# A change to a kernel

A Trainium2 kernel in raw Bass. Each change is traced through the code before it is run; then its result is given, and at the end why.

## The inputs

From the reference program:

~~~python
D_MODEL = 1024
BATCH = 1
SEQ = 512
DEPTH = 2
GRID_W = 64
CTX_LEN = 256
N_MIXERS = 2
N_HEADS = 16
HEAD_DIM = D_MODEL // N_HEADS
NA_KH = 8
NA_KW = 16
SWA_KV_HEADS = 4
SWA_GROUP = N_HEADS // SWA_KV_HEADS
SWA_WINDOW = 128
SWA_BLOCK = 128
D_FF = 4 * D_MODEL
ROPE_BASE = 10000.0
NORM_EPS = 1e-6
NEG_INF = -1e30
N_NA_LAYERS = (DEPTH + 1) // 2
N_SWA_LAYERS = DEPTH // 2
EPS = 1e-6
DA_HEADS = 8
DA_QK_DIM = 64
DA_V_DIM = 2 * DA_QK_DIM
DA_WIDTH = DA_HEADS * DA_V_DIM
Q_BLOCK = 128
ML_HEADS = 4
ML_QK_DIM = 128
ML_V_DIM = 256
ML_WIDTH = ML_HEADS * ML_V_DIM
ML_CHUNK = 128
CONV_WIDTH = 4
SG_GROUPS = 8
SG_CHUNK = 128
SG_WIDTH = 2 * D_MODEL
SG_GROUP_DIM = SG_WIDTH // SG_GROUPS
EVEN_SIZES = (
    DA_HEADS * 2 * DA_QK_DIM,
    DA_HEADS * 2 * DA_QK_DIM,
    DA_WIDTH,
    DA_WIDTH,
    2 * ML_HEADS * ML_QK_DIM,
    ML_WIDTH,
    ML_HEADS,
    ML_HEADS,
    ML_WIDTH,
    ML_WIDTH,
)
EVEN_IN = sum(EVEN_SIZES)
ODD_SIZES = (SG_WIDTH, SG_WIDTH, SG_WIDTH)
def setup_inputs(seed=0):
    out = dict(first_inputs(seed))
    for name, value in second_inputs(seed + 1).items():
        if name != "x":
            out[name + "_2"] = value
    return out
def setup_inputs(seed=0):
    import zlib
    import numpy as np
    out = dict(_drawn_inputs(seed))
    spreads = {}
    factors = {'g_mix': 8.0,
     'g_mlp': 2.837,
     'na_q_gain': 8.0,
     'na_k_gain': 8.0,
     'na_rpb': 8.0,
     'swa_q_gain': 8.0,
     'swa_k_gain': 8.0,
     'swa_sink': 8.0,
     'l0_b_igate_2': 64.0,
     'l0_conv_b_2': 28.59,
     'l0_lambda_q1_2': 18.622,
     'l0_lambda_k1_2': 3.608,
     'l0_lambda_q2_2': 3.496,
     'l0_lambda_k2_2': 200.0,
     'l1_sg_norm_g_2': 29.44,
     'l0_pre_g_2': 3.869,
     'l0_b_fgate_2': 3.567,
     'l0_da_head_g_2': 8.0,
     'l0_ml_head_g_2': 8.0,
     'l0_post_g_2': 6.79,
     'l1_pre_g_2': 4.105,
     'l1_b_spatial_2': 7.535,
     'l1_post_g_2': 7.058}
    for name, (base, spread) in spreads.items():
        noise = np.random.default_rng([zlib.crc32(name.encode()), seed]).standard_normal(out[name].shape)
        drawn = base * np.exp(spread * noise) if base else spread * noise
        out[name] = __import__('jax').numpy.asarray(drawn.astype(out[name].dtype))
    for name, factor in factors.items():
        out[name] = (out[name] * factor).astype(out[name].dtype)
    return out
~~~

## The kernel

This version passes the check below. Parts that the changes do not touch are left out, as marked.

~~~python
# ... lines 1 to 4 stand in the diff
ALU = mybir.AluOpType
ACT = mybir.ActivationFunctionType
F32 = mybir.dt.float32
F32R = mybir.dt.float32r
AX_X = mybir.AxisListType.X
P = 128
DM = 1024
KT = DM // P
LAT = 512
CTX = 256
TOK = LAT + CTX
# ... lines 16 to 25 left out
CHUNK = 2048
# ... lines 27 to 52 left out
    def __init__(self, sem):
        self.sem, self.base = sem, CREDIT
    def plan(self, before=(), body=(), rounds=0, after=()):
# ... lines 56 to 60 left out
    def at(self, name, i=None, back=0):
        before, body, after = self.parts
        if name in before:
            return self.base + before.index(name) + 1
        if name in after:
            return self.base + len(before) + len(body) * self.rounds + after.index(name) + 1
        const = self.base + len(before) + body.index(name) + 1 - back * len(body)
        return i * len(body) + const
    def so_far(self, i=None):
        before, body, _ = self.parts
# ... lines 71 to 83 left out
        before, body, _ = self.parts
# ... lines 85 to 90 left out
    def __init__(self, logs, order):
        self.logs, self.order = logs, order
        self.names = [g for g, _, _ in order]
# ... lines 94 to 106 left out
def own(eng, log, i=None):
    eng.wait_ge(log.sem, log.so_far(i))
# ... lines 109 to 126 left out
    m.mod = sb("mod", [P, 2, 6, KT, 2])
    m.gsc = sb("gsc", [P, 2, 2, KT, 2])
    m.misc = sb("misc", [P, 8])
    m.ada_in, m.ada_loads = [sem("ada_in0"), sem("ada_in1")], [0, 0]
    m.bank = ctx.enter_context(nc.psum_tensor("bank", [P, 8, 512], F32))
    m.lin = [m.bank[:, 2 * b:2 * b + 2, :].rearrange("p a b -> p (a b)") for b in range(4)]
# ... lines 133 to 135 left out
    m.A, m.D, m.G, m.E = (Steps(sem(x)) for x in
                          ("scalar_steps", "vector_steps", "gpsimd_steps", "tensor_steps"))
# ... lines 138 to 153 left out
def col(m, name):
    a, b = VEC[name]
    return m.vec[:, a:b]
# ... lines 157 to 162 left out
def prefetch_loop(sp, m, rounds, widths, last=0):
# ... lines 164 to 177 left out
def split_hi(act, m, const, mult, i, width=CHUNK):
# ... lines 179 to 186 left out
def split_lo(pool, m, c, s, width=CHUNK):
    pool.wait_ge(m.hi_split, m.s0 + c + 1)
    low_part(pool, m, s, width).then_inc(m.lo_split, 1)
# ... lines 190 to 211 left out
def keep_busy(pe, m, out, n):
    for _ in range(n):
        pe.matmul(out, cst(m, "ones"), m.cst[:, 0:LAT], start=True, stop=True)
def spans(tok):
    return [(0, LAT, 0)] + ([(LAT, TOK, 1)] if tok > LAT else [])
def project(pe, m, out, slot, ncols, c0, tok, width=P, ready=None):
# ... lines 218 to 243 left out
    def __init__(self, m, sq, acc, rstd):
        self.m, self.sq, self.acc, self.rstd, self.n = m, sq, acc, rstd, m.stats_used
        m.stats_used += 1
# ... lines 247 to 250 left out
    def rooted(self):
        return self.m.st_rooted.at(self.n + 1)
# ... lines 253 to 273 left out
        act.activation(self.rstd, out, ACT.Ln, bias=m.misc[:, 0:1], scale=1.0 / DM).then_inc(m.st_logged.sem)
        act.wait_ge(*m.st_logged.at(self.n + 1))
        act.activation(self.rstd, self.rstd, ACT.Exp, scale=-0.5).then_inc(m.st_rooted.sem)
# ... lines 277 to 279 left out
    sq0, sq1, acc, rstd = (m.h[:, 2 * x:2 * x + 2, LAT:TOK] for x in range(4))
# ... lines 281 to 284 left out
    def __init__(self, m, sq, acc, rstd, tok):
        self.m, self.sq, self.acc, self.rstd, self.tok = m, sq, acc, rstd, tok
    def act(self, act, second):
        m, A, D, E, tok = self.m, self.m.A, self.m.D, self.m.E, self.tok
# ... lines 289 to 300 left out
        m, D = self.m, self.m.D
# ... lines 302 to 306 left out
        A, D = self.m.A, self.m.D
# ... lines 308 to 312 left out
class Ahead:
    def __init__(self, m, first, second, slots):
        self.m, self.loads = m, (first, second)
        self.landed_in = [m.shared("ahead_in0"), m.shared("ahead_in1")]
        self.hi, self.lo = m.shared("ahead_hi"), m.shared("ahead_lo")
        for s in range(2):
            m.spent(f"ahead_in{s}", 16 * len(self.loads[s]))
        m.spent("ahead_hi", slots)
        m.spent("ahead_lo", slots)
    def width(self, s):
        return max(cols.stop for cols, *_ in self.loads[s])
    def load(self, sp, s):
        for cols, src, *part in self.loads[s]:
            dst = self.m.raw[:, s, cols]
            if len(src.shape) == 3:
                dst = dst.rearrange("p (k n) -> p k n", k=KT)
            if part:
                dst = dst[:, :, part[0]]
            sp.dma_start(dst, src).then_inc(self.landed_in[s].sem, 16)
# ... lines 332 to 337 left out
    def low_quarter(self, eng, s, x):
# ... lines 339 to 343 left out
        if x == 3:
            ins.then_inc(self.lo.sem)
    def low(self, eng, s):
        m, w = self.m, slice(0, self.width(s))
        eng.wait_ge(*self.hi.at(s + 1))
        low_part(eng, m, s, w.stop).then_inc(self.lo.sem)
def grid(tokens):
    return tokens.rearrange("p (r c) -> p r c", r=GRID_H)
# ... lines 352 to 358 stand in the diff
        self.scaled, self.high, self.low = (m.shared("norm_" + x) for x in ("scaled", "high", "low"))
        for x in ("scaled", "high", "low"):
            m.spent("norm_" + x, len(self.items))
    def ready(self, k, w=0):
        return self.low.at(KT * w + k + 1)
# ... lines 364 to 366 left out
    def act(self, act, first=0, last=None):
# ... lines 368 to 375 left out
    def dve(self, dve):
        m = self.m
        def scale(n):
            k, a, b, w = self.items[n]
            if n >= len(self.tmp):
                dve.wait_ge(*self.low.at(n - len(self.tmp) + 1))
# ... lines 382 to 389 left out
        def low(n):
            k, a, b, w = self.items[n]
            dve.wait_ge(*self.high.at(n + 1))
            if self.shift is None:
                ins = dve.tensor_tensor(m.ul[:, k, a:b], self.place(n), m.uh[:, k, a:b].bitcast(F32), ALU.subtract)
            else:
# ... lines 396 to 401 stand in the diff
                scale(n + 1)
            low(n)
# ... lines 404 to 426 left out
def prologue(nc, m):
    A, D, E = m.A, m.D, m.E
# ... lines 429 to 439 left out
        norm = Norm(m, sb("n_sq", [P, 2, TOK]), sb("n_acc", [P, TOK]), m.rstd, TOK)
# ... lines 441 to 544 left out
class Modulation:
    LAST = N_ADA - 1
    def __init__(self, m, sb):
        self.m = m
        self.ring = sb("ada_ring", [P, 3, CHUNK // 2])
        self.acc = sb("ada_acc", [P, 3, 2, 2 * P])
        self.landed = [Count(m.ada_ring_in[x], 32) for x in range(3)]
        self.step = Count(m.sem("ada_steps"))
# ... lines 553 to 555 left out
    def load(self, sp, h, chunk, part):
        src = self.m.stream[chunk] if isinstance(chunk, int) else self.m.stream[bass.ds(chunk, 1)].rearrange(
            "a p w -> p (a w)")
        w = slice(part * CHUNK // 2, (part + 1) * CHUNK // 2)
        sp.dma_start(self.ring[:, h, :], src[:, w]).then_inc(self.landed[h].sem, 16)
    def done(self, halves):
        return self.step.sem, self.step.base + 8 * halves
    def rows(self, dve, h, place, part, first=0, last=4):
        m, at = self.m, self.step
# ... lines 565 to 584 left out
    def added(self, dve, out, c):
# ... lines 586 to 588 left out
    def biased(self, dve, c):
        l, s, k = mod_at(self.m, c)
        b = col(self.m, "ada_b")[:, 2 * c:2 * c + 2][:, :, None].broadcast_to([P, 2, 2])
        return dve.tensor_tensor(self.m.mod[:, l, s, k, :], self.m.mod[:, l, s, k, :], b, ALU.add)
    def columns(self, pe, out, place):
        for t in range(2):
            for x in range(2):
# ... lines 596 to 602 stand in the diff
    with ExitStack() as ctx:
# ... lines 604 to 610 stand in the diff
            after = Stats(m, (relu[:, 0, 0, :], relu[:, 0, 1, :]), relu[:, 1, 0, :], rstd)
        else:
            after = late_stats(m)
        coming = Ahead(m, first, second, 2)
        square = sb("square", [P, 2, tok])
        hid_h, hid_l = sb("hid_hi", [P, 2, 2, tok], F32R), sb("hid_lo", [P, 2, 2, tok], F32R)
        ada = Modulation(m, sb) if layer == 0 else None
# ... lines 618 to 636 left out
        else:
            D.plan(up_dve("a") + up_dve("b"), down("x", "e_") + up_dve("c") + down("y", "e_") + up_dve("d"),
                   rounds, down("v", "e_") + down("w", "e_"))
# ... lines 640 to 648 stand in the diff
                        sp.wait_ge(m.lo_split, m.s0 + i * 4 + u + 1)
                        load_chunk(sp, m, u % 2, N_ADA + m.c0 + i * 4 + u + 2, CHUNK)
# ... lines 651 to 657 left out
                    sp.wait_ge(*ada.done(1))
                    ada.load(sp, 0, 25, 1)
                    weights(2)
                    sp.wait_ge(*ada.done(2))
                    modulation(0, 0)
                    weights(3)
                    sp.wait_ge(*ada.done(3))
                    modulation(0, 1)
                    sp.wait_ge(*ada.done(4))
# ... lines 667 to 699 left out
            def _(act):
# ... lines 701 to 727 left out
                for k in range(KT):
                    act.wait_ge(D.sem, D.at(f"e_w{k}"))
                    after.square(act, k, m.h[:, k, :] if layer == 0 else quarters(m.h[:, k, 0:LAT]))
                coming.high(act, 1)
                after.root(act, m.lin[1][:, 0:tok] if layer == 0 else quarters(m.lin[1][:, 0:tok]))
            @block.gpsimd
# ... lines 734 to 739 stand in the diff
                    wait_chunk(pe, m, 0)
                    wh, wl = (w[:, 0, :].rearrange("p (k n) -> p k n", k=KT) for w in (m.wh, m.wl))
                    for a, b, w in spans(tok):
                        for k in range(KT):
                            pe.wait_ge(*norm.ready(k, w))
# ... lines 745 to 750 left out
                def modulation(i):
                    pe.wait_ge(*ada.done(i * 6 + 4))
                    ada.turn(pe, place("x", 7)[:, 0:LAT], 1)
                    ada.turn(pe, place("x", 7)[:, LAT:2 * LAT], 2).then_inc(*E.mark("ada_c"))
                def modulation_a(i):
                    pe.wait_ge(*ada.done(i * 6 + 6))
                    ada.turn(pe, place("y", 7)[:, 0:LAT], 0).then_inc(*E.mark("ada_d"))
                def up(g, c, slot, i, waits, between=None):
                    wait_chunk(pe, m, c)
                    for t in range(2):
# ... lines 761 to 764 left out
                        project(pe, m, place(g, t), slot, 256, t * P, tok).then_inc(*E.mark(f"{g}{t}"))
                def down_(g, par, c, slot, hidden, waits):
# ... lines 767 to 771 left out
                    for n in range(KT):
                        if ada and g == "w" and n == 7:
                            pe.wait_ge(*ada.done(48))
# ... lines 775 to 780 left out
                        for a, b, _ in spans(tok):
                            for k in range(2):
                                last = mm3(pe, place(g, n)[:, a:b], wh[:, k, n * P:n * P + P],
# ... lines 784 to 790 stand in the diff
# ... lines 791 to 805 left out
                down_("w", 1, 4 * rounds + 3, 1, [("lo_d1", (z,))],
# ... lines 807 to 813 stand in the diff
# ... lines 814 to 878 left out
                else:
                    up("b", 1, None)
                    with dve.Fori(0, rounds) as i:
                        down_("x", i)
# ... lines 883 to 888 stand in the diff
                    dve.wait_ge(E.sem, E.at("ada_w"))
                    ada.added(dve, place("w", 4)[:, 0:LAT], 47).then_inc(*D.mark("ada_w"))
                    for c in (45, 46):
# ... lines 892 to 906 stand in the diff
    for log in (m.A, m.D, m.E, m.G):
        log.close()
class Attention:
    def __init__(self, sb, m, units, s_sb, sink=None, kn="kn", v_step="e_v"):
        self.m, self.units, self.s_sb, self.sink, self.kn, self.v_step = m, units, s_sb, sink, kn, v_step
        n = len(units)
        self.n = n
        self.per = n // len({u["head"] for u in units})
        self.e = sb("e", [P, 2, TOK])
        self.stat = sb("stat", [P, n, 8])
        a, d, e, self.order = [], [], ["s0", "s1"], []
        d += self.max_names(0) + self.max_names(1)
        a += self.exp_names(0)
        for u in range(n):
            if u + 1 < n:
                a += self.exp_names(u + 1)
            a += [f"e_pt{u}"]
            d += self.norm_names(u)
            if u + 2 < n:
                d += self.max_names(u + 2)
                e += [f"s{u + 2}"]
            e += [f"pt{u}"]
            self.order.append((f"pt{u}", (u + 1) % 2, "A"))
            if u % self.per == self.per - 1:
                hd = u // self.per
                a += [f"yh{hd}"]
                d += [f"e_y{hd}"]
                e += [f"y{hd}"]
                self.order.append((f"y{hd}", u % 2, "D"))
        self.a, self.d, self.e_names = a, d, e
# ... lines 937 to 983 left out
        m, D = self.m, self.m.D
        bank, st = m.lin[2 + u % 2], self.stat[:, u, :]
# ... lines 986 to 1011 left out
        m, D, st = self.m, self.m.D, self.stat[:, u, :]
# ... lines 1013 to 1027 left out
        m, D = self.m, self.m.D
# ... lines 1029 to 1045 left out
        bank, near = m.lin[2 + u % 2], self.near(u)
# ... lines 1047 to 1081 left out
class Count:
    def __init__(self, sem, base=0):
        self.sem, self.base = sem, base
    def at(self, n):
        return self.sem, self.base + n
class Linear:
    def __init__(self, m, banks, done, free):
        self.banks, self.done, self.free = [m.bank[:, b, :] for b in banks], done, free
        self.count = len(self.banks)
    def out(self, n):
        return self.banks[n % self.count]
# ... lines 1093 to 1098 left out
def na_stage(nc, m):
    A, D, E = m.A, m.D, m.E
    QK, NEAR = 3, 4
    with ExitStack() as ctx:
# ... lines 1103 to 1108 left out
        s_sb = sb("s", [P, 2, LOC])
# ... lines 1110 to 1116 stand in the diff
        def count(name):
# ... lines 1118 to 1121 left out
        lin_done, lin_free = count("lin_done"), [count("lin_free0"), count("lin_free1")]
# ... lines 1123 to 1126 left out
        lin = Linear(m, (0, 1), lin_done, lin_free)
# ... lines 1128 to 1132 left out
        fills = [("qk", 0), ("vv", 0)]
# ... lines 1134 to 1138 left out
        projected, summed_sq = (0, 1, 3), (2, 4, 5)
        chunk_at, c = {}, 8
        for n, at in ((3, (1, 3)), (4, (7,)), (5, (9,)), (6, (12,)), (7, (14,)), (8, (17,)), (9, (19,)), (10, (22,)),
                      (11, (24,)), (12, (27,)), (13, (29,)), (14, (32, 33)), (15, (34, 36))):
# ... lines 1143 to 1149 left out
        order = [("qk", 0, x) for x in range(6)] + [("vv", 0, x) for x in range(3)]
# ... lines 1151 to 1182 left out
            return bias[:, hd, (0, 1, 1, 2)[t], :].rearrange("p (r c) -> p c r", c=GRID_W)[:, a:b, :]
# ... lines 1184 to 1190 stand in the diff
                    n, (kind, j) = fill[f], f
                    s = n % 2
                    if n >= 2:
                        sp.wait_ge(*chunk_lo.at(n - 1))
                    if kind == "qk":
                        sp.dma_start(m.raw[:, s, :], m.stream[N_ADA + 3 * j]).then_inc(chunk_in[s].sem, 16)
                    else:
                        for p in range(2):
                            c = N_ADA + 3 * (2 * j + p) + (1 if kind == "vv" else 2)
                            sp.dma_start(m.raw[:, s, p * KT * P:(p + 1) * KT * P],
                                         m.stream[c, :, 0:KT * P]).then_inc(chunk_in[s].sem, 16)
                def load_bias(i, block, done):
                    for r in range(GRID_H):
                        c, o = ((0, 6 - r) if r < 7 else (GRID_W, 0))
                        c, o = c + (0, 16, 48)[block], o * GRID_W
                        sp.dma_start(bias[r:P:GRID_H, :, block, :],
                                     m.in_bias[2 * i:2 * i + 2, c:c + 16, o:o + LAT].rearrange(
                                         "h p w -> p h w")).then_inc(done.sem, 16)
# ... lines 1209 to 1250 left out
            def _(pool):
                for n in range(1, len(fills)):
                    s = n % 2
                    pool.wait_ge(*chunk_hi.at(n + 1))
# ... lines 1255 to 1260 stand in the diff
                    n = fill[f]
# ... lines 1262 to 1280 left out
                def values(j, p):
# ... lines 1282 to 1377 left out
            def _(dve):
# ... lines 1379 to 1466 left out
                for G, (i, t) in enumerate(groups):
# ... lines 1468 to 1487 left out
                    if G in chunk_at:
# ... lines 1489 to 1492 left out
                        if c % 24 // 4 in (1, 4):
                            dve.wait_ge(*lin.read(n))
# ... lines 1495 to 1501 stand in the diff
# ... lines 1502 to 1506 left out
                def qk_first():
                    pe.wait_ge(*chunk_lo.at(fill["qk", 0] + 1))
                    wh, wl = columns(("qk", 0), 0), columns(("qk", 0), 1)
                    for k in range(KT):
                        pe.wait_ge(*norm.ready(k))
# ... lines 1512 to 1680 left out
                        scores(G + 2)
# ... lines 1682 to 1688 stand in the diff
    return after
def key_loads(m, at):
    out = []
    for g in range(KV_HEADS):
        part = slice(g % 2 * DH, g % 2 * DH + DH)
# ... lines 1694 to 1700 stand in the diff
        sb = scratch(nc, ctx, m)
# ... lines 1702 to 1707 left out
        s_sb = sb("s", [P, 2, 3 * P + 1])
# ... lines 1709 to 1715 stand in the diff
            return Count(m.sem("swa_" + name))
# ... lines 1717 to 1719 left out
        lin_done, lin_free = count("lin_done"), [count("lin_free0"), count("lin_free1")]
        squared, rstd_done = count("squared"), count("rstd")
        by_sin, by_cos, added, roped = count("by_sin"), count("by_cos"), count("added"), count("roped")
# ... lines 1723 to 1726 left out
        lin = Linear(m, (0, 1), lin_done, lin_free)
# ... lines 1728 to 1731 left out
        fills = [("q", 0), ("kk", 0), ("vv", 0), ("q", 1), ("q", 2), ("wo", 0), ("q", 3), ("wo", 1), ("wo", 2), ("wo", 3)]
# ... lines 1733 to 1741 left out
        order = [("q", 0, 0), ("q", 0, 1), ("kk", 0, 0), ("q", 0, 2), ("q", 0, 3), ("kk", 0, 1)]
# ... lines 1743 to 1779 left out
        def near(t):
            a, b = max(0, t - 1) * P, min(4, t + 2) * P
# ... lines 1782 to 1788 stand in the diff
                    n, (kind, j), s = fill[f], f, slot[f]
                    if n >= 4:
                        sp.wait_ge(*chunk_lo.at(n - 3))
                    if kind == "q":
                        sp.dma_start(m.raw[:, s, :], m.stream[PRE + 3 * j]).then_inc(chunk_in[s].sem, 16)
                    elif kind == "wo":
                        sp.dma_start(m.raw[:, s, :], m.stream[PRE + 3 * j + 2]).then_inc(chunk_in[s].sem, 16)
                    else:
                        for g in range(KV_HEADS):
# ... lines 1798 to 1804 stand in the diff
                sp.dma_start(band[:, :], m.in_cst[:, CST["band"][0]:CST["band"][1]]).then_inc(tables_in.sem, 16)
                for f in fills[4:5]:
                    load(f)
# ... lines 1808 to 1810 left out
                for s in range(2):
                    sp.wait_ge(*chunk_lo.at(len(fills) - 3 + s))
                    load_chunk(sp, m, s, PRE + 3 * KV_HEADS + s, CHUNK)
            @block.gpsimd
            def _(pool):
                for n, f in list(enumerate(fills))[2:]:
# ... lines 1817 to 1822 stand in the diff
# ... lines 1823 to 1826 left out
                def square(f, p):
# ... lines 1828 to 1833 left out
                    act.activation(x_of(f, p), out, ACT.Copy,
                                   scale=col(m, f[0][0] + "_swa")).then_inc(lin.free[n % 2].sem)
# ... lines 1836 to 1847 left out
                def values(p):
# ... lines 1849 to 1925 left out
            def _(dve):
# ... lines 1927 to 2015 left out
                for k in range(KT):
# ... lines 2017 to 2019 left out
                    if 1 <= k < 5:
                        w = slice((k - 1) * LAT, k * LAT)
# ... lines 2022 to 2028 stand in the diff
# ... lines 2029 to 2038 left out
                def queries_first():
                    wh, wl = columns(m.wh, ("q", 0)), columns(m.wl, ("q", 0))
                    for k in range(KT):
                        pe.wait_ge(*norm.ready(k))
# ... lines 2043 to 2145 left out
                def weigh(G):
# ... lines 2147 to 2156 left out
                    for k in range(n + 2):
                        tile = a // P + k if k < n else 4 + k - n
                        for hd in range(2):
                            p = pt[:, hd, k * P:k * P + P] if k < n or w == CTX else pt[
                                :, 2, hd * CTX + (k - n) * P:hd * CTX + (k - n + 1) * P]
# ... lines 2162 to 2169 stand in the diff
                keys(0, 1)
# ... lines 2171 to 2201 left out
                        scores(G + 2)
# ... lines 2203 to 2209 stand in the diff
    return after
def add_y(dve, m, buffer, n, name, i):
    dve.wait_ge(m.E.sem, m.E.at(name, i))
# ... lines 2213 to 2219 stand in the diff
    with ExitStack() as ctx:
        sb = scratch(nc, ctx, m)
# ... lines 2222 to 2225 left out
        s_sb, e, pt = sb("s", [P, 2, LAT]), sb("e", [P, 2, LAT]), sb("pt", [P, LAT])
# ... lines 2227 to 2233 stand in the diff
        chunk_in = [count("chunk_in0"), count("chunk_in1")]
        chunk_hi, chunk_lo = count("chunk_hi"), count("chunk_lo")
        causal_in = count("causal_in")
        lin_done, lin_free = count("lin_done"), [count("lin_free0"), count("lin_free1")]
# ... lines 2238 to 2241 left out
        o_gated, o_normed, y_high, y_done = count("o_gated"), count("o_normed"), count("y_high"), count("y_done")
        lin = Linear(m, (0, 1), lin_done, lin_free)
        coming = Ahead(m, *([(slice(0, CHUNK), m.stream[PRE + 3 * H + s])] for s in range(2)), 1)
# ... lines 2245 to 2248 left out
        fills = [("qk", 0), ("vv", 0)]
# ... lines 2250 to 2256 left out
        order = [("q", 0), ("k", 0), ("vv", 0, 0), ("vv", 0, 1)]
# ... lines 2258 to 2282 left out
        def banks(G):
            return m.bank[:, 2 + 2 * (G % 2):4 + 2 * (G % 2), :]
        def o_bank(i):
# ... lines 2286 to 2292 stand in the diff
                    n, (kind, j) = fill[f], f
                    s = n % 2
                    if n >= 4:
                        sp.wait_ge(*chunk_lo.at(n - 3))
                    if kind == "qk":
                        sp.dma_start(m.raw[:, s, :], m.stream[PRE + 3 * j]).then_inc(chunk_in[s].sem, 16)
                    elif kind == "wo":
                        for h in range(2):
                            sp.dma_start(m.raw[:, s, h * KT * P:(h + 1) * KT * P],
                                         m.stream[PRE + 3 * (2 * j + h) + 2, :, 0:KT * P]).then_inc(
                                chunk_in[s].sem, 16)
                    else:
                        c0 = 0 if kind == "vv" else P
                        for h in range(2):
# ... lines 2307 to 2314 stand in the diff
                    coming.load(sp, s)
# ... lines 2316 to 2323 left out
            def _(act):
# ... lines 2325 to 2339 left out
                def values(j, p):
# ... lines 2341 to 2549 left out
            def _(pe):
# ... lines 2551 to 2635 left out
                def weigh(G):
# ... lines 2637 to 2643 left out
                    for b in range(t + 1):
# ... lines 2645 to 2652 stand in the diff
                values(0, 1)
                for G, (i, t) in enumerate(units):
# ... lines 2655 to 2697 left out
                keep_busy(pe, m, lin.out(use["wo", H // 2 - 1, 0]), 2)
                for k in range(KT):
                    output(H // 2 - 1, k)
# ... lines 2701 to 2711 stand in the diff
        sb = scratch(nc, ctx, m)
# ... lines 2713 to 2730 left out
        em, den, rstd = sb("e_m", [P, LAT]), sb("den", [P, LAT]), sb("rstd", [P, LAT])
# ... lines 2732 to 2742 left out
        lin_done, lin_free = m.shared("lin_done"), [m.shared(f"lin_free{n}") for n in range(8)]
        squared, rstd_done, z_exp, y_done, y_high = (m.shared(n) for n in ("squared", "rooted", "z_act", "y_done", "y_high"))
# ... lines 2745 to 2749 left out
        lin = Linear(m, range(8), lin_done, lin_free)
        post = late_stats(m)
        coming = Ahead(m, *(value_loads(m, PRE + 5 * H, s) for s in range(2)), 2)
# ... lines 2753 to 2758 left out
        fills = [("qk", 0), ("v", 0)]
# ... lines 2760 to 2764 left out
        order = [("q", 0), ("k", 0), ("gates",), ("v", 0, 0), ("v", 0, 1)]
# ... lines 2766 to 2782 left out
        def used(n):
# ... lines 2784 to 2800 stand in the diff
                    sp.wait_ge(*lower(len(fills) - 2 + s))
                    coming.load(sp, s)
# ... lines 2803 to 2810 left out
            def _(act):
# ... lines 2812 to 2884 left out
                def high_y(i):
                    act.wait_ge(*y_normed.at(i + 1))
                    if i >= 2:
# ... lines 2888 to 2893 stand in the diff
# ... lines 2894 to 2899 left out
                act.activation(gf, lin.out(n)[32:32 + H, :], ACT.Identity, bias=col(m, "b_f")[0:H, :]).then_inc(
# ... lines 2901 to 3193 left out
            def _(pe):
# ... lines 3195 to 3293 left out
                def project_out(i, tiles=range(KT)):
                    pe.wait_ge(*lower(fill["wo", i]))
                    pe.wait_ge(*y_done.at(i + 1))
                    wh, wl = columns(m.wh, "wo", i), columns(m.wl, "wo", i)
                    for k in tiles:
                        n, c = use["wo", i, k], slice(k * P, k * P + P)
                        pe.wait_ge(*lin.before(n))
                        for a in range(2):
                            r = slice(2 * a, 2 * a + 2)
# ... lines 3303 to 3309 stand in the diff
                values(0, 1)
# ... lines 3311 to 3356 left out
def odd_stage(nc, m, post0, first_fills, out):
    NC, G, GD, PRE = LAT // P, 8, 256, N_ADA + 3 * PAIRS + 32 + 3 * KV_HEADS + 32 + 24 + 20
    with ExitStack() as ctx:
# ... lines 3360 to 3362 left out
        rstd = sb("rstd", [P, LAT])
# ... lines 3364 to 3376 left out
        lin_done, lin_free = m.shared("lin_done"), [m.shared(f"lin_free{n}") for n in range(8)]
        squared, rooted, z_act, y_done, y_high = (m.shared(n) for n in ("squared", "rooted", "z_act", "y_done", "y_high"))
# ... lines 3379 to 3382 left out
        lin = Linear(m, range(8), lin_done, lin_free)
        fills = [("v", x) for x in range(G)]
# ... lines 3385 to 3389 left out
        order = [("v", 0, c) for c in range(NC)] + [("sum",), ("columns",)]
# ... lines 3391 to 3401 left out
        def landed(n):
# ... lines 3403 to 3409 stand in the diff
                sp.dma_start(bsp[:, :], m.in_bsp).then_inc(small_in.sem, 16)
                sp.dma_start(keep[:, :], m.in_cst[:, CST["keep"][0]:CST["keep"][1]]).then_inc(small_in.sem, 16)
                for n in range(2, len(fills)):
                    kind, i = fills[n]
                    if n == 3:
                        sp.wait_ge(*first_fills.lo.at(2))
                    if n >= 4:
                        sp.wait_ge(*lower(n - 2))
# ... lines 3418 to 3420 left out
                    else:
                        sp.dma_start(m.raw[:, n % 2, :], m.stream[PRE + index[kind](i)]).then_inc(
# ... lines 3423 to 3596 left out
                def low(i):
                    dve.wait_ge(*y_high.at(i + 1))
                    dve.tensor_tensor(yl[i % 2], y4, yh[i % 2].bitcast(F32), ALU.subtract).then_inc(y_low.sem)
# ... lines 3600 to 3728 left out
def program(nc, ins, out):
    with ExitStack() as ctx:
        m = allocate(nc, ctx)
        m.ctx = ctx
        m.stream, m.in_vec, m.in_cst, m.in_h, m.in_bias, m.in_bsp, m.in_wsp, m.in_gate = ins
        with ExitStack() as first:
            m.rstd = first.enter_context(nc.sbuf_tensor("rstd_first", [P, TOK], F32))
            m.cc = first.enter_context(nc.sbuf_tensor("silu_c", [P, KT, 32], F32))
# ... lines 3737 to 3752 stand in the diff
# ... lines 3753 to 3757 left out
    for layer in range(2):
# ... lines 3759 to 3834 left out
    first = (p % 32) < 16
# ... lines 3836 to 3866 left out
    for at, cols in ((0, w[:, 0:4]), (32, w[:, 4:8])):
# ... lines 3868 to 3887 left out
~~~

## The check

Each version is built for the chip and then run in the instruction-level simulator with its race detector on. The run must end, and the outputs must be finite and agree with the reference within bounds. A version can fail by a data race, a semaphore race, a deadlock, NaN or inf, wrong values, a read of memory that it has not written, or a refusal by the build. The simulator fills memory that was never written with NaN and refuses most reads of bytes that still belong to an earlier tile.

## Change 1, to the kernel above

~~~diff
--- before.py
+++ after.py
@@ -1,4 +1,4 @@
-from contextlib import ExitStack
+from contextlib import ExitStack, nullcontext
 import numpy as np
 import concourse.bass as bass
 from concourse import mybir
@@ -352,7 +352,8 @@
 def columns_as_rows(tokens):
     return tokens.rearrange("p (c r) -> p r c", r=GRID_H)
 class Apply:
-    def __init__(self, m, rstd, tok, gain, shift, tmp, by_columns=False):
+    def __init__(self, m, before, rstd, tok, gain, shift, tmp, by_columns=False):
+        self.before = before
         self.m, self.rstd, self.gain, self.shift, self.tmp = m, rstd, gain, shift, tmp
         self.by_columns = by_columns
         self.items = [(k, a, b, w) for a, b, w in spans(tok) for k in range(KT)]
@@ -396,6 +397,8 @@
                 ins = dve.scalar_tensor_tensor(out=m.ul[:, k, a:b], in0=self.place(n), scalar=self.shift(k, w),
                                                in1=m.uh[:, k, a:b].bitcast(F32), op0=ALU.add, op1=ALU.subtract)
             ins.then_inc(self.low.sem)
+        if self.before:
+            dve.wait_ge(*self.before.rooted())
         scale(0)
         for n in range(len(self.items)):
             if n + 1 < len(self.items):
@@ -596,7 +599,8 @@
                 ins = pe.matmul(out[:, 2 * t + x:2 * t + x + 1], self.acc[:, place, x, t * P:t * P + P],
                                 cst(self.m, "ones")[:, 0:1], start=True, stop=True)
         return ins
-def mlp_stage(nc, m, layer, tok, rstd, first, second):
+def mlp_stage(nc, m, layer, tok, before, first, second):
+    rstd = before.rstd
     A, D, E = m.A, m.D, m.E
     blocks = F_MLP // 256
     rounds = blocks // 2 - 1
@@ -604,7 +608,7 @@
         sb = scratch(nc, ctx, m)
         relu = sb("relu", [P, 2, 2, tok])
         flat = relu[:, :, :, :].rearrange("p a t n -> p (a t n)")
-        norm = Apply(m, rstd, tok, lambda k, w: m.gsc[:, layer, 1, k, w:w + 1],
+        norm = Apply(m, before, rstd, tok, lambda k, w: m.gsc[:, layer, 1, k, w:w + 1],
                      lambda k, w: m.mod[:, layer, 3, k, w:w + 1],
                      [flat[:, n * LAT:(n + 1) * LAT] for n in range(4 * tok // LAT)])
         if layer == 0:
@@ -640,9 +644,10 @@
             E.plan(up_pe("a") + up_pe("b"), down("x") + up_pe("c") + down("y") + up_pe("d"), rounds,
                    down("v") + down("w"))
         m.G.plan()
-        with nc.Block() as block:
+        with nullcontext(m.block) as block:
             @block.sync
             def _(sp):
+                sp.wait_ge(*before.rooted())
                 if ada:
                     def weights(u, i=0):
                         sp.wait_ge(m.hi_split, m.s0 + i * 4 + u + 1)
@@ -734,6 +739,7 @@
             def _(pool):
                 split_lo_loop(pool, m, 8, [CHUNK] * 4, last=True)
                 after.add(pool)
+                coming.low(pool, 1)
             @block.tensor
             def _(pe):
                 def up_first():
@@ -784,7 +790,6 @@
                                            wl[:, k, n * P:n * P + P], hid_h[:, par, k, a:b],
                                            hid_l[:, par, k, a:b], k == 0, k == 1)
                         last.then_inc(*E.mark(f"{g}{n}"))
-                keep_busy(pe, m, m.lin[0][:, 0:LAT], 2)
                 up_first()
                 up("b", 1, 1, None, lambda t: [])
                 with pe.Fori(0, rounds) as i:
@@ -807,7 +812,7 @@
                       lambda n: [(D, f"e_v{n + 4}", ())] if n < 4 else [(D, f"e_w{n - 4}", ())])
                 after.sum(pe, [(m.lin[1][:, a:b], (lambda t, a=a, b=b: t[:, a:b]) if layer == 0 else (lambda t: t))
                                for a, b, _ in spans(tok)])
-                keep_busy(pe, m, m.lin[3][:, 0:LAT], 2)
+                keep_busy(pe, m, m.lin[3][:, 0:LAT], 4)
             @block.vector
             def _(dve):
                 def up(g, par, i, between=None):
@@ -883,6 +888,13 @@
                         up("c", 0, i)
                         down_("y", i)
                         up("d", 1, i)
+                if ada:
+                    own(dve, D)
+                    for l in (1, 4):
+                        n = KT * (2 + l // 4)
+                        dve.scalar_tensor_tensor(out=m.gsc[:, 1, l // 4, :, :], in0=m.mod[:, 1, l, :, :], scalar=1.0,
+                                                 in1=col(m, "g_rms")[:, n:n + KT][:, :, None].broadcast_to([P, KT, 2]),
+                                                 op0=ALU.add, op1=ALU.mult)
                 down_("v", None)
                 down_("w", None)
                 if ada:
@@ -892,15 +904,8 @@
                         mod_add(dve, m, place("w", 4)[:, LAT + 4 * (c - 45):LAT + 4 * (c - 44)], c)
                     own(dve, D)
                     ada.biased(dve, 47).then_inc(*D.mark("bias_w"))
-                    own(dve, D)
-                    for l in (1, 4):
-                        n = KT * (2 + l // 4)
-                        dve.scalar_tensor_tensor(out=m.gsc[:, 1, l // 4, :, :], in0=m.mod[:, 1, l, :, :], scalar=1.0,
-                                                 in1=col(m, "g_rms")[:, n:n + KT][:, :, None].broadcast_to([P, KT, 2]),
-                                                 op0=ALU.add, op1=ALU.mult)
-                coming.low(dve, 1)
     finish_stage(m, 32)
-    return after
+    return after, coming
 def finish_stage(m, chunks, splits=None):
     m.c0 += chunks
     m.s0 += chunks if splits is None else splits
@@ -1110,7 +1115,7 @@
         e = sb("e", [P, 2, LOC + CTX])
         pt = sb("pt", [P, 2, LOC + CTX])
         stat = sb("stat", [P, 2, 16])
-        norm = Apply(m, m.rstd, TOK, lambda k, w: m.gsc[:, 0, 0, k, w:w + 1],
+        norm = Apply(m, None, m.rstd, TOK, lambda k, w: m.gsc[:, 0, 0, k, w:w + 1],
                      lambda k, w: m.mod[:, 0, 0, k, w:w + 1],
                      [pt[:, 0, :], pt[:, 1, :], s_sb[:, :, :].rearrange("p h n -> p (h n)")], by_columns=True)
         after = Stats(m, (qkn[:, 0, 0, :], qkn[:, 0, 1, :]), qkn[:, 1, 0, :], m.rstd[:, :])
@@ -1184,7 +1189,7 @@
         def by_columns(x):
             return x.rearrange("p (c r) -> p c r", r=GRID_H)
         ada_landed = {}
-        with nc.Block() as block:
+        with nullcontext(m.block) as block:
             @block.sync
             def _(sp):
                 def load(f):
@@ -1255,6 +1260,7 @@
                     low_part(pool, m, s).then_inc(chunk_lo.sem)
                 split_lo(pool, m, 0, 0)
                 after.add(pool)
+                split_lo(pool, m, 1, 1)
             @block.scalar
             def _(act):
                 def high(f):
@@ -1495,7 +1501,6 @@
                             mod_gain(dve, m, c)
                 for x in range(4):
                     gated(3, x)
-                split_lo(dve, m, 1, 1)
             @block.tensor
             def _(pe):
                 def columns(f, n):
@@ -1682,7 +1687,7 @@
                 for x in range(4):
                     output(3, x)
                 after.sum(pe, [(m.lin[1][:, a:b], lambda t, a=a, b=b: t[:, a:b]) for a, b, _ in spans(TOK)])
-                keep_busy(pe, m, m.bank[:, 4, :], 2)
+                keep_busy(pe, m, m.bank[:, 4, :], 4)
         for name in PER_UNIT:
             m.spent(name, len(groups))
     finish_stage(m, 3 * PAIRS, 0)
@@ -1694,7 +1699,7 @@
         src = m.stream[at + 3 * g + 1, :, 0:KT * P].rearrange("p (k n) -> p k n", k=KT)[:, :, part]
         out.append((slice(g // 2 * KT * P, (g // 2 + 1) * KT * P), src, part))
     return out
-def swa_stage(nc, m, rstd_u):
+def swa_stage(nc, m, before, loaded):
     A, D, E = m.A, m.D, m.E
     TILES, PRE = 4, N_ADA + 3 * PAIRS + 32
     with ExitStack() as ctx:
@@ -1709,7 +1714,7 @@
         e = sb("e", [P, 2, 3 * P + 1 + CTX])
         pt = sb("pt", [P, 3, LAT])
         stat = sb("stat", [P, 2, 16])
-        norm = Apply(m, rstd_u, TOK, lambda k, w: m.gsc[:, 1, 0, k, w:w + 1],
+        norm = Apply(m, before, before.rstd, TOK, lambda k, w: m.gsc[:, 1, 0, k, w:w + 1],
                      lambda k, w: m.mod[:, 1, 0, k, w:w + 1], [pt[:, n, :] for n in range(3)] + [e[:, n, 0:LAT] for n in range(2)])
         after = late_stats(m)
         def count(name):
@@ -1782,7 +1787,7 @@
             return a, b, b - a, a - (t - 1) * P
         def context_scores(s, t, hd):
             return s[:, hd, CTX:LAT] if near(t)[2] == CTX else s[:, 2, hd * CTX:hd * CTX + CTX]
-        with nc.Block() as block:
+        with nullcontext(m.block) as block:
             @block.sync
             def _(sp):
                 def load(f):
@@ -1798,7 +1803,9 @@
                             sp.dma_start(m.raw[:, s, g * KT * DH:(g + 1) * KT * DH],
                                          m.stream[PRE + 3 * g + 1, :, KT * P:KT * (P + DH)]).then_inc(
                                 chunk_in[s].sem, 16)
+                sp.wait_ge(*before.rooted())
                 load(fills[2])
+                sp.wait_ge(*loaded.lo.at(2))
                 load(fills[3])
                 sp.dma_start(table[:, :, :].rearrange("p a n -> p (a n)"),
                              m.in_cst[:, CST["cos"][0]:CST["sin"][1]]).then_inc(tables_in.sem, 16)
@@ -1817,6 +1824,7 @@
                     pool.wait_ge(*chunk_hi.at(n - 1))
                     low_part(pool, m, slot[f]).then_inc(chunk_lo.sem)
                 after.add(pool)
+                split_lo(pool, m, 1, 1)
             @block.scalar
             def _(act):
                 def high(f):
@@ -2022,7 +2030,6 @@
                         ins = dve.tensor_tensor(m.wl[:, 0, w], m.raw[:, 0, w], m.wh[:, 0, w].bitcast(F32), ALU.subtract)
                     if k == 4:
                         ins.then_inc(m.lo_split, 1)
-                split_lo(dve, m, 1, 1)
             @block.tensor
             def _(pe):
                 def columns(w, f):
@@ -2162,8 +2169,8 @@
                             ins = pe.matmul(s[half(hd), 2, 0:P], v[:, tile, g * DH:g * DH + DH], p, start=(k == 0),
                                             stop=(k == n + 1))
                     ins.then_inc(weighed.sem)
-                keep_busy(pe, m, lin.out(0), 2)
                 queries_first()
+                pe.wait_ge(*loaded.lo.at(2))
                 keys(0, 0)
                 sums(("q", 0), 0)
                 swaps(("q", 0), 0)
@@ -2203,7 +2210,7 @@
                 for k in range(KT):
                     output(3, k)
                 after.sum(pe, [(m.bank[:, 2, :], lambda t: t)])
-                keep_busy(pe, m, m.bank[:, 3, :], 2)
+                keep_busy(pe, m, m.bank[:, 3, :], 4)
         for name in PER_UNIT:
             m.spent(name, len(units))
     finish_stage(m, 3 * KV_HEADS, 0)
@@ -2213,7 +2220,7 @@
     own(dve, m.D, i)
     dve.tensor_tensor(m.y[:, n, :], m.lin[buffer][:, 0:LAT], m.y[:, n, :],
                       ALU.add).then_inc(*m.D.mark(f"e_{name}"))
-def diff_stage(nc, m, rstd_u):
+def diff_stage(nc, m, before, loaded):
     A, D, E = m.A, m.D, m.E
     H, TILES, PRE = 8, 4, N_ADA + 3 * PAIRS + 32 + 3 * KV_HEADS + 32
     m.y = m.ctx.enter_context(nc.sbuf_tensor("y_sum", [P, KT, LAT], F32))
@@ -2227,7 +2234,7 @@
         stat = sb("stat", [P, 2, 8])
         o, sq = sb("o", [P, LAT]), sb("sq", [P, LAT])
         yh, yl = sb("y_hi", [P, 4, LAT], F32R), sb("y_lo", [P, 4, LAT], F32R)
-        norm = Apply(m, rstd_u, LAT, lambda k, w: col(m, "pre0")[:, k:k + 1], None,
+        norm = Apply(m, before, before.rstd, LAT, lambda k, w: col(m, "pre0")[:, k:k + 1], None,
                      [t[:, n, :] for t in (z, gate) for n in range(2)])
         def count(name):
             return Count(m.sem("diff_" + name))
@@ -2286,7 +2293,7 @@
             return m.bank[:, 6 + i % 2, :]
         def half(c):
             return slice(DH * c, DH * c + DH)
-        with nc.Block() as block:
+        with nullcontext(m.block) as block:
             @block.sync
             def _(sp):
                 def load(f):
@@ -2307,8 +2314,11 @@
                             src = m.stream[PRE + 3 * (2 * j + h) + 1].rearrange("p (k n) -> p k n", k=KT)
                             dst = m.raw[:, s, h * KT * P:(h + 1) * KT * P].rearrange("p (k n) -> p k n", k=KT)
                             sp.dma_start(dst, src[:, :, c0:c0 + P]).then_inc(chunk_in[s].sem, 16)
+                sp.wait_ge(*before.rooted())
                 sp.dma_start(causal[:, :], m.in_cst[:, CST["causal"][0]:CST["causal"][1]]).then_inc(causal_in.sem, 16)
-                for f in fills[2:]:
+                load(fills[2])
+                sp.wait_ge(*loaded.lo.at(2))
+                for f in fills[3:]:
                     load(f)
                 for s in range(2):
                     sp.wait_ge(*chunk_lo.at(len(fills) - 3 + s))
@@ -2645,8 +2655,8 @@
                         ins = pe.matmul(o_bank(i)[:, t * P:t * P + P], v[:, i // 2 % 2, b, i % 2 * P:i % 2 * P + P],
                                         pt[:, b * P:b * P + P], start=(b == 0), stop=(b == t))
                     ins.then_inc(weighed.sem)
-                keep_busy(pe, m, lin.out(0), 2)
                 project_first()
+                pe.wait_ge(*loaded.lo.at(2))
                 values(0, 0)
                 scores(0)
                 scores(1)
@@ -2701,11 +2711,11 @@
         for name in PER_UNIT:
             m.spent(name, len(units))
     finish_stage(m, 3 * H, 0)
-    return coming
+    return coming, y_done.at(H), lin_done.at(len(order)), [f.at((len(order) + 1 - b) // 2) for b, f in enumerate(lin_free)]
 def value_loads(m, c, s):
     n = CHUNK // 2
     return [(slice(a * n, a * n + n), m.stream[c + a, :, s * n:s * n + n]) for a in range(2)]
-def mlstm_stage(nc, m, loaded):
+def mlstm_stage(nc, m, loaded, attended, projected, added):
     A, D, E = m.A, m.D, m.E
     H, NC, PRE = 4, LAT // P, N_ADA + 3 * PAIRS + 32 + 3 * KV_HEADS + 32 + 24
     with ExitStack() as ctx:
@@ -2784,17 +2794,17 @@
             return lin_done.at(last_use[fills[n][0]](fills[n][1]) + 1)
         def lower(n):
             return chunk_lo.at(n)
-        with nc.Block() as block:
+        with nullcontext(m.block) as block:
             @block.sync
             def _(sp):
+                sp.wait_ge(*attended)
                 sp.dma_start(hm[:, :, :].rearrange("p a n -> p (a n)"), m.in_gate).then_inc(gates_in.sem, 16)
                 sp.dma_start(mask_t[:, :], m.in_cst[:, CST["causal_t"][0]:CST["causal_t"][1]]).then_inc(
                     gates_in.sem, 16)
                 sp.dma_start(starts, m.in_cst[0:H, CST["starts"][0]:CST["starts"][1]]).then_inc(gates_in.sem, 16)
                 for n, (kind, i) in enumerate(fills):
                     if n >= 2:
-                        if n >= 3:
-                            sp.wait_ge(*lower(n - 2))
+                        sp.wait_ge(*(lower(n - 2) if n >= 3 else loaded.lo.at(1)))
                         sp.dma_start(m.raw[:, n % 2, :], m.stream[PRE + 5 * i + part[kind]]).then_inc(
                             chunk_in[n % 2].sem, 16)
                 for s in range(2):
@@ -2888,6 +2898,7 @@
                         act.wait_ge(*used(fill["wo", i - 2]))
                     act.activation(yh[i % 2], hm4, ACT.Copy).then_inc(y_high.sem)
                 act.wait_ge(*loaded.landed(1))
+                act.wait_ge(*projected)
                 high(1)
                 act.wait_ge(*gates_in.at(48))
                 act.activation(wg_h, hm4, ACT.Copy).then_inc(*A.mark("wg_h"))
@@ -3303,7 +3314,10 @@
                             ins = mm3(pe, lin.out(n), wh[:, a, c], wl[:, a, c], yh[i % 2][:, r, :], yl[i % 2][:, r, :], a == 0,
                                       a == 1)
                         ins.then_inc(lin_done.sem)
+                pe.wait_ge(*loaded.lo.at(1))
+                pe.wait_ge(*added[0])
                 project_half("qk", 0, 0, ("q", 0))
+                pe.wait_ge(*added[1])
                 project_half("qk", 0, 1, ("k", 0))
                 gates()
                 values(0, 0)
@@ -3403,7 +3417,7 @@
             return chunk_in[n % 2].at(16 * sum(2 if fills[x][0] == "v" else 1 for x in range(2 + n % 2, n + 1, 2)))
         def lower(n):
             return chunk_lo.at(n - 1)
-        with nc.Block() as block:
+        with nullcontext(m.block) as block:
             @block.sync
             def _(sp):
                 sp.dma_start(wm[:, :, :], m.in_wsp.rearrange("g s t -> s g t")).then_inc(small_in.sem, 16)
@@ -3737,16 +3751,17 @@
             m.part = first.enter_context(nc.sbuf_tensor("mod_part", [P, 2 * P], F32))
             m.sel = first.enter_context(nc.sbuf_tensor("mod_sel", [P, 2], F32))
             prologue(nc, m)
+            m.block = ctx.enter_context(nc.Block())
             stats = na_stage(nc, m)
             at = N_ADA + 3 * PAIRS + 32
-            stats = mlp_stage(nc, m, 0, TOK, stats.rstd, [(slice(0, CHUNK), m.stream[at])], key_loads(m, at))
-            stats = swa_stage(nc, m, stats.rstd)
+            stats, coming = mlp_stage(nc, m, 0, TOK, stats, [(slice(0, CHUNK), m.stream[at])], key_loads(m, at))
+            stats = swa_stage(nc, m, stats, coming)
         at += 3 * KV_HEADS + 32
         values = [(slice(h * KT * P, (h + 1) * KT * P),
                    m.stream[at + 3 * h + 1].rearrange("p (k n) -> p k n", k=KT)[:, :, 0:P]) for h in range(2)]
-        stats = mlp_stage(nc, m, 1, LAT, stats.rstd, [(slice(0, CHUNK), m.stream[at])], values)
-        loaded = diff_stage(nc, m, stats.rstd)
-        post0, first_fills = mlstm_stage(nc, m, loaded)
+        stats, coming = mlp_stage(nc, m, 1, LAT, stats, [(slice(0, CHUNK), m.stream[at])], values)
+        loaded, *done = diff_stage(nc, m, stats, coming)
+        post0, first_fills = mlstm_stage(nc, m, loaded, *done)
         odd_stage(nc, m, post0, first_fills, out)
 def columns(w, ranges):
     w = np.concatenate([w[:, a:b] for a, b in ranges], axis=1)
~~~

### Trace

1. Hunks in order.
- Import of `nullcontext`.
- `Apply` takes `before`, and its DVE part waits `before.rooted()` ahead of `scale(0)`.
- `mlp_stage` takes `before`; its sync queue first waits `before.rooted()`. `coming.low(…, 1)` moves from DVE to Pool, the first `keep_busy` goes, and the last one grows to 4 on `m.lin[3]`. The `gsc` writes move ahead of `down_("v")`, and the stage returns `coming`.
- `na_stage`: `Apply` gets None, `split_lo(…, 1, 1)` moves to Pool, `keep_busy` on bank 4 becomes 4.
- `swa_stage`: sync waits on rooted and `loaded.lo.at(2)`, `split_lo` moves to Pool, PE waits `loaded.lo.at(2)`, bank 3 `keep_busy` becomes 4.
- `diff_stage`: similar waits, and three more return values.
- `mlstm_stage`: waits on `attended`, `projected`, `added`, and `loaded.lo.at(1)`.
- `odd_stage`: only the block line changes.
- `program`: one `nc.Block()` is entered after `prologue` and shared by all later stages.

2. The shared block changes the meaning of every stage end. Before, `with nc.Block() as block` closed at each stage. Now `nullcontext(m.block)` closes nothing, so each engine runs from one stage's code into the next. Scratch tiles live in a per-stage `ExitStack`, so the next stage may receive the same SBUF bytes. Every first write of a stage to such bytes needs to be ordered after their old readers and writers.

3. The moved `gsc` writes. They read `m.mod[:, 1, l]` for l = 1 and 4. `biased` writes two k per chunk, and `c % 24 // 4` appears as the set number, so set 1 of layer 1 is chunks 28 to 31 and set 4 is 40 to 43. F_MLP is 4096, so blocks = 16 and rounds = 7. The tail handles 45, 46 and 47, all in set 5. Does the move read unfinished gains? The tail chunks do not touch sets 1 or 4, and `own(dve, D)` stands in front. The later e_w marks come after these writes on the FIFO Vector queue, so the rooted wait in the next stage also covers them. That suspicion closes.

4. Are two engines incrementing `lo_split` in `swa_stage`? DVE increments for chunk 0 at `k == 4`, and Pool now increments for chunk 1 after `after.add(pool)`. The statistics need tile k = 7, whose DVE update follows the k = 4 increment in program order. The inner waits of `add` are left out, so this is only apparently ordered: DVE, ACT square, Pool add, Pool increment. No fault is shown. In `na_stage` both increments now sit on Pool.

5. PSUM between na, mlp and swa. The statistics output in `m.lin[1]` or bank 2 is read by ACT's `Ln`. Next-stage PE starts in `up_first` or `queries_first` with `pe.wait_ge(*norm.ready(...))`. `norm.ready(0)` needs `low`, behind DVE's rooted wait, which follows the Ln. The old opening `keep_busy` calls, which had no such wait, are removed. The lengthened closing calls write banks 4, 3 or `m.lin[3]`, not the statistics bank. Closed.

6. Raw slots entering swa. `load(fills[3])` now follows `loaded.lo.at(2)`, and `keys(0, 0)` waits for the same value on PE. `load(fills[2])` follows rooted. The quarter-wise low of slot 0 has its call site left out, so its order before rooted is not visible. In diff the printed form is the same.

7. diff into mlstm. `added` holds `lin_free` counts `(len(order) + 1 - b) // 2`: for an even order of N entries this is N/2 for both banks. PE waits for bank 0 before `project_half("qk", 0, 0, …)` and bank 1 before the next. ACT waits `projected` before `high(1)`, so the old projection has finished reading `wh` slot 1. Sync waits `attended`, then writes `hm`, `mask_t` and `starts`. PE may still read `y_hi`/`y_lo` then; whether those bytes overlap depends on allocation lines left out. Sync's n = 2 load waits `loaded.lo.at(1)`, because raw slot 0 is consumed by that low part.

8. mlstm into odd. The mlstm sync queue ends its printed loop with
`sp.wait_ge(*lower(len(fills) - 2 + s))`, `coming.load(sp, s)`
for s = 0 and 1. So raw slots 0 and 1 receive the first two odd fills by DMA. Here `coming = Ahead(m, …, 2)` becomes `first_fills`.
The odd sync queue then starts with `sp.dma_start(wm[:, :, :], …)`, `bsp`, `keep`, with no wait.

9. What does the odd loop do on its first trips? At n = 2 neither `if n == 3` nor `if n >= 4` applies, so the DMA to raw slot `2 % 2 = 0` has no wait. At n = 3 it waits `first_fills.lo.at(2)`. At n = 4 it waits `lower(2)`. Thus n = 2 overwrites slot 0 with nothing printed saying that `coming.load(sp, 0)` has landed, or that ACT's high and the low subtraction have read it. Before, the closed block supplied that. The matching hazard in mlstm did receive `loaded.lo.at(1)` at n = 2; here nothing was added.

10. Could queue order close it? The Trainium skill's DMA page says that two DMAs through the same engine are not ordered in their writes and that only the completion semaphore orders them. Two SP DMAs into raw slot 0 are therefore a write against a write. The compute reads of slot 0 are also unordered with the second. Sync's last printed waits concern lows of mlstm's own last fills, not of the ahead loads, so they do not cover it. Lines after `coming.load(sp, s)` are partly left out; nothing printed there waits.

11. The three small loads have the same gap. `wm`, `bsp` and `keep` go to odd scratch, while mlstm's DVE, ACT and PE may still be in the last heads. The sync queue has passed only weight-low waits, far ahead of the last `project_out`. Where these tiles share bytes with mlstm scratch, the DMA races with live operands. Addresses are not printed, but step 9 needs no address reasoning, since `m.raw` is one tile for all stages.

12. Weighing. The early boundaries look carefully rewired, and the uncertain points in steps 4, 6 and 7 rest on unseen lines. The odd boundary lost its barrier without a replacement. The race detector should report unordered accesses on raw slot 0 or on the scratch tiles before any value comparison. Wrong values are possible but come later. The forecast is a data race.

Verdict before the run: it fails with a data race (chance of passing: 17 in 100).

### Result

The version failed with a data race.

~~~text
RaceCondition: Single-core race (core 0)
WRITE(w_spatial_sb_8) without proper synchronization with prior op READ(rstd_7) which is DVE instruction #2620, but this WRITE is only synchronized with DVE instructions through #2614. The current op is SDMA packets on HWDGE queue of SP (qSPDynamicHW) engines 0,1,2,3,4,5,6,7,8,9,10,11,12,13,14,15 (#434 on engine 0).
Prior Instruction I-16340 : DVE TensorTensor wait:S[ml_y_gated]>=4 out=[dt.float32@h_m_7_set:[[1024, 128], [1, 1024]]] in=[dt.float32@h_m_7_set:[[1024, 128], [1, 1024]], dt.float32@rstd_7_set:[[512, 128], [0, 2], [1, 512]]] op=AluOpType.mult  update:S[ml_y_normed]++1
Current Instruction I-17927 :  SP DMACopy out=[dt.float32@w_spatial_sb_8_set:[[1024, 128], [128, 8], [1, 128]]] in=[dt.float32@w_spatial_set:[[128, 128], [16384, 8], [1, 128]]] queue=qSPDynamicHW mode=Copy oob_is_err=True cce_op=AluOpType.bypass single_packet=False ant_dge_precooked=True  update:S[late_small]+=16
~~~

## Trying a fix

Step 11 found it: DMA I-17927 writes `wm` (`w_spatial_sb_8`) over `rstd_7`, which DVE #2620 still reads; the queue was ordered only through #2614. SP needs mlstm's final `post.rooted()`. Step 9's unguarded slot-0 load at `n == 2` needs `first_fills.lo.at(2)` too.

~~~diff
--- before.py
+++ after.py
@@ -2811,4 +2811,5 @@
                     sp.wait_ge(*lower(len(fills) - 2 + s))
                     coming.load(sp, s)
+                sp.wait_ge(*post.rooted())
             @block.gpsimd
             def _(pool):
@@ -3426,5 +3427,5 @@
                 for n in range(2, len(fills)):
                     kind, i = fills[n]
-                    if n == 3:
+                    if n == 2:
                         sp.wait_ge(*first_fills.lo.at(2))
                     if n >= 4:
~~~

The final root likely follows the last projections and their statistics, so all three small loads come after mlstm's scratch readers. Waiting for both lows at `n == 2` covers slots 0 and 1 without counting a partial total, and n = 3 inherits it. A deadlock would need the root or slot 1's low to depend on a later odd load, which seems unlikely. The larger risk is another missing wait in odd's unprinted compute queues. Chance of passing: 77 in 100.

The patched version passed the check.

The passing run (not on a chip) shows the patched version free of the reported race. Of the two added waits, only `post.rooted()` stands before the `wm` copy on the SP queue, so the wait at `n == 2` cannot order that copy. The cause's "needs `first_fills.lo.at(2)` too" was not shown: the message does not name the `n == 2` load. That load writes only slot 0, while the count includes slot 1's low; whether a count of 1 would prove slot 0's low rests on `low` calls that are left out. The root's place rested on left-out lines, as the forecast's "likely" admits.

## Why change 1 failed

Scratch bytes that a later stage reuses need an order from their last uses to their new writer; this rule comes from the code and the message. Before the change, the close of the mLSTM stage's `nc.Block()` protected these lines.

A chip would likely be harmed: queues run independently, and the copy could replace `rstd` while VectorE reads it (not run).

The trace in hindsight. The forecast was right. Step 11 holds the reported fault. Steps 9 and 10 ranked another pair first, the n = 2 load into raw slot 0. The message does not name it, and the `wm` copy stands earlier on the same queue. In the patched version that load is behind both `post.rooted()` and `first_fills.lo.at(2)`, so the passing run does not tell whether it needed a wait of its own; in the failing version it was not reached.

Step 11 has one false phrase, "has passed only weight-low waits": the queue also passed `sp.wait_ge(*attended)`, which concerns the diff stage's y and does not help.

Steps 4, 6, 7 and 11 rested partly on left-out lines. The passing run, with the hunks of steps 4, 6 and 7 unchanged, shows no race there, and the message settles that `wm` shares bytes with mLSTM scratch.

To carry over. When per-stage blocks are merged into one while scratch is still released per stage, check for each stage that every first write to its scratch, by a DMA or an engine, is ordered after the last uses of the earlier scratch bytes that it overwrites.
